# A change to a kernel

A Trainium2 kernel in Tile for eight cores. Each change is traced through the code before it is run; then its result is given, and at the end why.

## The inputs

From the reference program:

~~~python
D_MODEL = 2048
BATCH = 1
SEQ = 512
DEPTH = 1
HEAD_DIM = 128
N_HEADS = D_MODEL // HEAD_DIM
DIFF_HEADS = N_HEADS // 4
FOX_HEADS = (N_HEADS - DIFF_HEADS) // 2
SB_HEADS = N_HEADS - DIFF_HEADS - FOX_HEADS
DIFF_QK_DIM = HEAD_DIM // 2
FOX_W = FOX_HEADS * HEAD_DIM
SB_W = SB_HEADS * HEAD_DIM
DIFF_W = DIFF_HEADS * HEAD_DIM
DIFF_QK_W = DIFF_HEADS * 2 * DIFF_QK_DIM
MIX_W = FOX_W + SB_W + DIFF_W
SPLIT_SIZES = (FOX_W, FOX_W, FOX_W, FOX_W,
               SB_W, SB_W, SB_W, SB_W,
               DIFF_QK_W, DIFF_QK_W, DIFF_W, DIFF_W,
               FOX_HEADS)
VALUE_COLS = (False, False, True, False,
              False, False, True, False,
              False, False, True, False,
              False)
IN_W = sum(SPLIT_SIZES)
Q_BLOCK = 128
DEEPNORM_ALPHA = (2 * DEPTH) ** 0.25
DEEPNORM_BETA = (8 * DEPTH) ** -0.25
LN_EPS = 1e-5
SUBLN_EPS = 1e-5
NEG_INF = -1e30
kernel_name = "hybrid_fox_stickbreak_diffattn_deepnorm"
def setup_float32(seed: int = 0) -> dict:
    key = jax.random.key(0)
    ks = jax.random.split(key, 8)
    x = jax.random.normal(ks[0], (BATCH, SEQ, D_MODEL), jnp.float32)
    col_scale = jnp.concatenate([
        jnp.full((n,), DEEPNORM_BETA if is_v else 1.0, jnp.float32)
        for n, is_v in zip(SPLIT_SIZES, VALUE_COLS)])
    w_in = jax.random.normal(ks[1], (DEPTH, D_MODEL, IN_W), jnp.float32) * (D_MODEL ** -0.5) * col_scale
    b_f = jax.random.uniform(ks[2], (DEPTH, FOX_HEADS), jnp.float32, 1.0, 5.0)
    diff_lambda = 0.1 * jax.random.normal(ks[3], (DEPTH, 4, DIFF_QK_DIM), jnp.float32)
    diff_subln_g = 1.0 + 0.02 * jax.random.normal(ks[4], (DEPTH, HEAD_DIM), jnp.float32)
    w_out = jax.random.normal(ks[5], (DEPTH, MIX_W, D_MODEL), jnp.float32) * (MIX_W ** -0.5) * DEEPNORM_BETA
    ln_g = 1.0 + 0.02 * jax.random.normal(ks[6], (DEPTH, D_MODEL), jnp.float32)
    ln_b = 0.02 * jax.random.normal(ks[7], (DEPTH, D_MODEL), jnp.float32)
    return {"x": x, "w_in": w_in, "b_f": b_f, "diff_lambda": diff_lambda,
            "diff_subln_g": diff_subln_g, "w_out": w_out, "ln_g": ln_g, "ln_b": ln_b}
def setup_float32(seed=0):
    import zlib
    import numpy as np
    out = dict(_drawn_inputs(seed))
    spreads = {}
    factors = {'b_f': 26.68, 'diff_lambda': 8.0, 'diff_subln_g': 32.197, 'ln_g': 7.761, 'ln_b': 7.89}
    for name, (base, spread) in spreads.items():
        noise = np.random.default_rng([zlib.crc32(name.encode()), seed]).standard_normal(out[name].shape)
        drawn = base * np.exp(spread * noise) if base else spread * noise
        out[name] = __import__('jax').numpy.asarray(drawn.astype(out[name].dtype))
    for name, factor in factors.items():
        out[name] = (out[name] * factor).astype(out[name].dtype)
    return out
def setup_inputs():
    return {k: jnp.asarray(v).astype(jnp.bfloat16) for k, v in setup_float32(0).items()}
~~~

## The kernel

This version passes the check below.

~~~python
import math
import numpy as np
import concourse.bass as bass
from concourse import mybir
BF = mybir.dt.bfloat16
F32 = mybir.dt.float32
ALU = mybir.AluOpType
ACT = mybir.ActivationFunctionType
AX = mybir.AxisListType
GROUPS = [list(range(8))]
CORES = ("core_a", "core_b", "hbm")
BIG = 1e30
ALPHA = 2.0 ** 0.25
LAM_INIT = 0.8 - 0.6 * math.exp(0.0)
def input_shard_spec():
    return {
        "w_out": (None, None, CORES),
        "ln_g": (None, CORES),
        "ln_b": (None, CORES),
    }
def kernel(tc, ins, outs):
    nc = tc.nc
    out = outs[0]
    x = ins["x"][0]
    w_in = ins["w_in"][0]
    pid = nc.partition_id()
    kind_idx = (pid * 11) >> 5
    def within(v, hi):
        return nc.s_assert_within(v, 0, hi, skip_runtime_bounds_check_because="pid is in range(8)")
    slopes = nc.inline_tensor(
        np.array([[0, 0]] * 6 + [[2.0 ** -2, 2.0 ** -4], [2.0 ** -6, 2.0 ** -8]], dtype=np.float32), name="slopes")
    from contextlib import ExitStack
    with ExitStack() as es:
        cp = es.enter_context(tc.sbuf_pool(name="const", bufs=1))
        wk = es.enter_context(tc.sbuf_pool(name="work", bufs=3))
        pp = es.enter_context(tc.psum_pool(name="ps", bufs=8))
        def bank(dt=F32):
            return pp.tile([128, 512 if dt == F32 else 1024], dt, name="bank", tag="bank")
        wv = w_in.rearrange("(k p) c -> p k c", p=128)
        xv = x.rearrange("(a p) d -> p a d", p=128)
        xT = cp.tile([128, 16, 512], BF, name="xT")
        chunks = [(0, 2), (2, 4), (4, 8), (8, 12), (12, 16)]
        wg = cp.tile([128, 16, 258], BF, name="wg")
        wqk = cp.tile([128, 16, 2, 256], BF, name="wqk")
        wvv = cp.tile([128, 16, 256], BF, name="wvv")
        wo = cp.tile([128, 16, 256], BF, name="wo")
        xres = cp.tile([128, 4, 256], BF, name="xres")
        lng = cp.tile([128, 256], BF, name="lng")
        lnb = cp.tile([128, 256], BF, name="lnb")
        bfb = cp.tile([128, 2], BF, name="bfb")
        slp = cp.tile([128, 2], F32, name="slp")
        lpb = cp.tile([128, 4, 64], BF, name="lpb")
        sgb = cp.tile([128, 128], BF, name="sgb")
        base = pid * 256 + kind_idx * 2304
        step = 768 - (kind_idx >> 1) * 256
        cols = [within(base + step * s_ if s_ else base, 8192 - 256) for s_ in range(4)]
        p3 = pid & 3
        fcol = (p3 - ((p3 + 1) >> 2)) * 2
        def xload(k0, k1):
            nc.sync.dma_start_transpose(out=xT[:, k0:k1, :], in_=x[:, k0 * 128:k1 * 128])
        def wload(eng, k0, k1):
            ks = slice(k0, k1)
            for s_ in range(2):
                eng.dma_start(out=wqk[:, ks, s_, :], in_=wv[:, ks, bass.ds(cols[s_], 256)])
        xload(0, 2)
        xload(2, 4)
        wload(nc.scalar, 0, 2)
        xload(4, 8)
        wload(nc.scalar, 2, 4)
        xload(8, 12)
        wload(nc.scalar, 4, 8)
        xload(12, 16)
        wload(nc.scalar, 8, 12)
        wload(nc.scalar, 12, 16)
        nc.sync.dma_start(out=bfb[:], in_=ins["b_f"][0:1, bass.ds(within(fcol, 4), 2)].to_broadcast([128, 2]))
        nc.sync.dma_start(out=slp[:], in_=slopes[bass.ds(within(pid, 7), 1), :].to_broadcast([128, 2]))
        nc.sync.dma_start(out=lpb[:].rearrange("p a b -> p (a b)"), in_=ins["diff_lambda"].rearrange("o a b -> o (a b)").to_broadcast([128, 256]))
        nc.sync.dma_start(out=sgb[:], in_=ins["diff_subln_g"][0:1, :].to_broadcast([128, 128]))
        nc.sync.dma_start(out=wg[:, 0:8, 0:256], in_=wv[:, 0:8, bass.ds(cols[3], 256)])
        nc.sync.dma_start(out=wg[:, :, 256:258], in_=wv[:, :, bass.ds(within(fcol + 8192, 8196), 2)])
        nc.sync.dma_start(out=wg[:, 8:16, 0:256], in_=wv[:, 8:16, bass.ds(cols[3], 256)])
        nc.sync.dma_start(out=wvv[:, 0:8, :], in_=wv[:, 0:8, bass.ds(cols[2], 256)])
        nc.sync.dma_start(out=wvv[:, 8:16, :], in_=wv[:, 8:16, bass.ds(cols[2], 256)])
        nc.sync.dma_start(out=wo[:], in_=ins["w_out"][0].rearrange("(k p) c -> p k c", p=128))
        nc.sync.dma_start(out=xres[:], in_=xv[:, :, bass.ds(within(pid * 256, 1792), 256)])
        nc.sync.dma_start(out=lng[:], in_=ins["ln_g"][0:1, :].to_broadcast([128, 256]))
        nc.sync.dma_start(out=lnb[:], in_=ins["ln_b"][0:1, :].to_broadcast([128, 256]))
        ident = cp.tile([128, 128], BF, name="ident")
        identf = cp.tile([128, 128], F32, name="identf")
        nc.gpsimd.memset(identf[:], 1.0)
        nc.gpsimd.affine_select(out=identf[:], in_=identf[:], compare_op=ALU.is_equal, fill=0.0, base=0, pattern=[[-1, 128]], channel_multiplier=1)
        nc.vector.tensor_copy(ident[:], identf[:])
        mqk = cp.tile([128, 128], BF, name="mqk")
        nc.gpsimd.memset(mqk[:], 0.0)
        nc.gpsimd.affine_select(out=mqk[:], in_=mqk[:], compare_op=ALU.is_ge, fill=BIG, base=0, pattern=[[-1, 128]], channel_multiplier=1)
        m01 = cp.tile([128, 128], BF, name="m01")
        nc.gpsimd.memset(m01[:], 1.0)
        nc.gpsimd.affine_select(out=m01[:], in_=m01[:], compare_op=ALU.is_gt, fill=0.0, base=0, pattern=[[1, 128]], channel_multiplier=-1)
        ntri = cp.tile([128, 128], BF, name="ntri")
        nc.gpsimd.memset(ntri[:], -1.0)
        nc.gpsimd.affine_select(out=ntri[:], in_=ntri[:], compare_op=ALU.is_ge, fill=0.0, base=0, pattern=[[-1, 128]], channel_multiplier=1)
        nones = cp.tile([128, 128], BF, name="nones")
        nc.vector.memset(nones[:], -1.0)
        sel = cp.tile([2, 2, 128], F32, name="sel")
        nc.gpsimd.memset(sel[:], -1.0)
        nc.gpsimd.affine_select(out=sel[:], in_=sel[:], compare_op=ALU.is_equal, fill=0.0, base=0, pattern=[[-1, 2], [0, 128]], channel_multiplier=1)
        ones2 = cp.tile([2, 512], F32, name="ones2")
        nc.vector.memset(ones2[:], 1.0)
        zero = cp.tile([128, 512], BF, name="zero")
        nc.vector.memset(zero[:], 0.0)
        epsc = cp.tile([128, 1], F32, name="epsc")
        nc.vector.memset(epsc[:], 1e-5)
        it = cp.tile([128, 512], F32, name="it")
        nc.gpsimd.iota(it[:], pattern=[[1, 512]], base=0, channel_multiplier=0, allow_small_or_imprecise_dtypes=True)
        Bt = [cp.tile([128, 512], F32, name=f"Bt{h}") for h in range(2)]
        sg4 = cp.tile([128, 2, 128], F32, name="sg4")
        for h in range(2):
            nc.gpsimd.tensor_scalar(out=Bt[h][:], in0=it[:], scalar1=slp[:, h:h + 1], scalar2=-1.0, op0=ALU.mult, op1=ALU.mult)
            nc.gpsimd.affine_select(out=Bt[h][:, 384:512], in_=Bt[h][:, 384:512], compare_op=ALU.is_ge, fill=BIG, base=0, pattern=[[-1, 128]], channel_multiplier=1)
        for h in range(2):
            nc.gpsimd.tensor_scalar(out=sg4[:, h, :], in0=sgb[:], scalar1=1.0 - LAM_INIT, scalar2=None, op0=ALU.mult)
        mine = [cp.tile([128, 2, 128], BF, name=f"mine{j}") for j in range(4)]
        allo = [cp.tile([128, 8, 2, 128], BF, name=f"allo{j}") for j in range(4)]
        st = [cp.tile([128, 6], F32, name=f"st{j}") for j in range(4)]
        allst = [cp.tile([128, 8, 6], F32, name=f"allst{j}") for j in range(4)]
        fin = [cp.tile([128, 256], BF, name=f"fin{j}") for j in range(4)]
        allfin = [cp.tile([128, 8, 256], BF, name=f"allfin{j}") for j in range(4)]
        def arm(cc, kind, root):
            sems = cc.sems
            npd = 2 if kind == "diff" else 1
            qs = {"fox": -(128 ** -0.5), "sb": 128 ** -0.5, "diff": -(64 ** -0.5)}[kind]
            nc.scalar.preload_act_table_set("natural_log_exp_and_others")
            Bb = [wk.tile([128, 512], F32, name=f"B{h}", bufs=1) for h in range(2)] if kind == "fox" else Bt
            qT, kT = [], []
            for h in range(2):
                qT.append(wk.tile([128, 512], BF, name=f"qT{h}", bufs=1))
                kT.append(wk.tile([128, 512], BF, name=f"kT{h}", bufs=1))
                nc.scalar.mul(qT[h][:], qk[0, h][:], qs)
                nc.vector.tensor_copy(kT[h][:], qk[1, h][:])
            if kind == "diff":
                pr = wk.tile([128, 2, 64], F32, name="pr", bufs=1)
                lpv = lpb[:].rearrange("p (a b) d -> p a b d", b=2)
                nc.vector.tensor_mul(pr[:], lpv[:, :, 0, :], lpv[:, :, 1, :])
                ls = wk.tile([128, 2], F32, name="ls", bufs=1)
                nc.vector.tensor_reduce(out=ls[:], in_=pr[:], axis=AX.X, op=ALU.add)
                nc.scalar.activation(ls[:], ls[:], ACT.Exp)
                nlam = wk.tile([128, 1], F32, name="nlam", bufs=1)
                nc.vector.tensor_scalar(out=nlam[:], in0=ls[:, 0:1], scalar1=ls[:, 1:2], scalar2=-1.0, op0=ALU.subtract, op1=ALU.mult)
                nc.vector.tensor_scalar(out=nlam[:], in0=nlam[:], scalar1=-LAM_INIT, scalar2=None, op0=ALU.add)
            ng = 258 if kind == "fox" else 256
            gsb = wk.tile([128, 4, 258], F32, name="gsb", bufs=1)
            def gproj(a):
                ps = bank()
                for k in range(16):
                    nc.tensor.matmul(ps[:, 0:ng], xT[:, k, a * 128:(a + 1) * 128], wg[:, k, 0:ng], start=k == 0, stop=k == 15)
                    if k < 15:
                        yield
                if a % 2 == 0:
                    nc.scalar.copy(gsb[:, a, 0:ng], ps[:, 0:ng])
                else:
                    nc.vector.tensor_copy(gsb[:, a, 0:ng], ps[:, 0:ng])
                nc.gpsimd.tensor_scalar(out=gc[:, a, :], in0=gsb[:, a, 0:256], scalar1=-40.0, scalar2=None, op0=ALU.max)
            gs = wk.tile([128, 4, 256], F32, name="gs", bufs=1)
            gc = wk.tile([128, 4, 256], F32, name="gc", bufs=1)
            def silu(a):
                nc.scalar.activation(gc[:, a, :], gc[:, a, :], ACT.Exp, scale=-1.0)
                nc.scalar.activation(gc[:, a, :], gc[:, a, :], ACT.Ln, bias=1.0)
                nc.scalar.activation(gc[:, a, :], gc[:, a, :], ACT.Exp, scale=-1.0)
                nc.gpsimd.tensor_mul(gs[:, a, :], gc[:, a, :], gsb[:, a, 0:256])
                if kind == "diff":
                    nc.gpsimd.tensor_mul(gs[:, a, :], gs[:, a, :], sg4[:].rearrange("p c d -> p (c d)"))
            vs = wk.tile([128, 4, 256], BF, name="vs", bufs=1)
            def vproj(a):
                ps = bank()
                for k in range(16):
                    nc.tensor.matmul(ps[:, 0:256], xT[:, k, a * 128:(a + 1) * 128], wvv[:, k, :], start=k == 0, stop=k == 15)
                    if k < 15:
                        yield
                nc.vector.tensor_copy(vs[:, a, :], ps[:, 0:256])
            Y = {}
            def out1(i):
                y = bank()
                for c in range(8):
                    for h in range(2):
                        nc.tensor.matmul(y[:, 0:256], allo[i][:, c, h, :], wo[:, 2 * c + h, :], start=c + h == 0, stop=c + h == 8)
                        if c + h < 8:
                            yield
                t = wk.tile([128, 256], F32, name="t", bufs=4)
                nc.vector.scalar_tensor_tensor(out=t[:], in0=xres[:, i, :], scalar=ALPHA, in1=y[:, 0:256], op0=ALU.mult, op1=ALU.add)
                nc.vector.bn_stats(st[i][:], t[:])
                inc = cc.remote_dma_broadcast_einops(allst[i][:], st[i][:], remote_sem=sems[4 + i], repeat="R p f -> S p R f")
                cc.wait_inc(sems[4 + i], inc, acquire=[allst[i][:]])
                Y[i] = t
            if kind == "fox":
                fills = [gproj(0), gproj(1), vproj(0), gproj(2), vproj(1), gproj(3), vproj(2), vproj(3)]
            elif kind == "diff":
                fills = [gproj(0), vproj(0), gproj(1), vproj(1), gproj(2), gproj(3), vproj(2), vproj(3)]
            else:
                fills = [gproj(0), vproj(0), gproj(1), vproj(1), gproj(2), vproj(2), gproj(3), vproj(3)]
            fills += [out1(i) for i in range(4)]
            sent = set()
            def fill(n):
                while n and fills and not (len(fills) <= 4 and 4 - len(fills) not in sent):
                    n -= 1
                    try:
                        next(fills[0])
                    except StopIteration:
                        fills.pop(0)
            def out2(i):
                t = Y[i]
                ag = wk.tile([128, 2], F32, name="ag", bufs=4)
                nc.vector.bn_aggr(ag[:], allst[i][:].rearrange("p a b -> p (a b)"))
                rs = wk.tile([128, 1], F32, name="rs", bufs=4)
                nc.scalar.activation(rs[:], ag[:, 1:2], ACT.Ln, bias=epsc[:])
                nc.scalar.activation(rs[:], rs[:], ACT.Exp, scale=-0.5)
                nc.vector.scalar_tensor_tensor(out=t[:], in0=t[:], scalar=ag[:, 0:1], in1=lng[:], op0=ALU.subtract, op1=ALU.mult)
                nc.vector.scalar_tensor_tensor(out=fin[i][:], in0=t[:], scalar=rs[:], in1=lnb[:], op0=ALU.mult, op1=ALU.add)
                w = 4 if root else 256
                if root:
                    nc.scalar.dma_start(out=out[0, i * 128:(i + 1) * 128, 0:256], in_=fin[i][:])
                inc = cc.remote_dma_broadcast_einops(allfin[i][:, :, 0:w], fin[i][:, 0:w], remote_sem=sems[8 + i], repeat="R p f -> S p R f")
                cc.wait_inc(sems[8 + i], inc, acquire=[allfin[i][:]])
                if root:
                    nc.sync.dma_start(out=out[0, i * 128:(i + 1) * 128, 256:2048].rearrange("p (r f) -> p r f", r=7), in_=allfin[i][:, 1:8, :])
            U = {}
            def Smm(u):
                h, i = u % 2, u // 2
                n = 128 * (i + 1)
                qsl = slice(i * 128, (i + 1) * 128)
                if kind == "sb":
                    z = bank()
                    for kb in range(i + 1):
                        nc.tensor.matmul(z[:, kb * 128:(kb + 1) * 128], kT[h][:, kb * 128:(kb + 1) * 128], qT[h][:, qsl], start=True, stop=True, skip_group_check=True)
                    U[u] = z
                    return
                U[u] = []
                for c in range(npd):
                    dsl = slice(c * 64, (c + 1) * 64) if kind == "diff" else slice(0, 128)
                    s = bank()
                    nc.tensor.matmul(s[:, 0:n], qT[h][dsl, qsl], kT[h][dsl, 0:n], start=True, stop=kind == "diff", skip_group_check=True)
                    if kind == "fox":
                        nc.tensor.matmul(s[:, n - 128:n], ident[:], mqk[:], start=False, stop=True, skip_group_check=True)
                    U[u].append(s)
            def Ssoft(u):
                h, i = u % 2, u // 2
                n = 128 * (i + 1)
                if kind == "sb":
                    z = U[u]
                    e = wk.tile([128, 512], F32, name="L", bufs=4)
                    nc.vector.tensor_scalar(out=e[:, 0:n], in0=z[:, 0:n], scalar1=40.0, scalar2=None, op0=ALU.min)
                    nc.scalar.activation(e[:, 0:n], e[:, 0:n], ACT.Exp)
                    nc.scalar.activation(e[:, 0:n], e[:, 0:n], ACT.Ln, bias=1.0)
                    U[u] = (z, e)
                    return
                Ps = []
                den = wk.tile([128, 2], F32, name="den", bufs=8)
                for c, s in enumerate(U[u]):
                    L = wk.tile([128, 512], F32, name="L", bufs=4)
                    mn = wk.tile([128, 1], F32, name="mn", bufs=4)
                    nc.vector.tensor_tensor_reduce(L[:, 0:n], s[:, 0:n], Bb[h][:, 512 - n:512] if kind == "diff" else Bb[h][:, 0:n], 1.0, 3.0e38, ALU.add, ALU.min, mn[:])
                    P = wk.tile([128, 512], BF, name="P", bufs=8)
                    nc.scalar.activation(P[:, 0:n], L[:, 0:n], ACT.Exp, bias=mn[:], scale=-1.0, accum_out=den[:, c:c + 1])
                    Ps.append(P)
                U[u] = (Ps, den)
            def M(u):
                h, i = u % 2, u // 2
                n = 128 * (i + 1)
                if kind == "sb":
                    z, e = U[u]
                    sp = wk.tile([128, 512], BF, name="spb", bufs=4)
                    nc.vector.tensor_max(sp[:, 0:n], z[:, 0:n], e[:, 0:n])
                    nc.vector.tensor_mul(sp[:, n - 128:n], sp[:, n - 128:n], m01[:])
                    U[u] = (z, sp)
                    return
                Ps, den = U[u]
                rd = wk.tile([128, 2], F32, name=f"rd{u}", bufs=1)
                nc.vector.reciprocal(rd[:, 0:1], den[:, npd - 1:npd])
                A = Ps[0]
                if kind == "diff":
                    e2 = wk.tile([128, 1], F32, name=f"e2{u}", bufs=1)
                    nc.vector.scalar_tensor_tensor(out=e2[:], in0=den[:, 0:1], scalar=1e-5, in1=den[:, 0:1], op0=ALU.mult, op1=ALU.mult)
                    r1 = wk.tile([128, 1], F32, name="r1", bufs=4)
                    nc.vector.scalar_tensor_tensor(out=r1[:], in0=rd[:, 0:1], scalar=nlam[:], in1=den[:, 0:1], op0=ALU.mult, op1=ALU.mult)
                    A = wk.tile([128, 128], BF, name="dg", bufs=4)
                    nc.vector.tensor_scalar(out=A[:], in0=ident[:], scalar1=r1[:], scalar2=None, op0=ALU.mult)
                    A = (Ps, A)
                U[u] = (A, e2 if kind == "diff" else rd)
            def T(u):
                h, i = u % 2, u // 2
                n = 128 * (i + 1)
                pt = wk.tile([128, 512], BF, name="pt", bufs=8)
                if kind == "sb":
                    z, sp = U[u]
                    nc.tensor.matmul(z[:, 0:n], ntri[:], sp[:, 0:n], start=False, stop=i == 0, skip_group_check=True)
                    for k2 in range(1, i + 1):
                        for kb in range(k2):
                            nc.tensor.matmul(z[:, kb * 128:(kb + 1) * 128], nones[:], sp[:, k2 * 128:(k2 + 1) * 128], start=False, stop=k2 == i, skip_group_check=True)
                    nc.scalar.activation(pt[:, 0:n], z[:, 0:n], ACT.Exp)
                    nc.gpsimd.tensor_mul(pt[:, n - 128:n], pt[:, n - 128:n], m01[:])
                    U[u] = (pt, None)
                    return
                A, rd = U[u]
                tp = bank(F32 if kind == "diff" else BF)
                for kb in range(i + 1):
                    ks = slice(kb * 128, (kb + 1) * 128)
                    if kind == "diff":
                        (P0, P1), dg = A
                        nc.tensor.matmul(tp[:, ks], P0[:, ks], ident[:], start=True, stop=False, skip_group_check=True)
                        nc.tensor.matmul(tp[:, ks], P1[:, ks], dg[:], start=False, stop=True, skip_group_check=True)
                    else:
                        nc.tensor.transpose(tp[:, ks], A[:, ks], ident[:])
                if kind == "diff" and h == 0:
                    nc.vector.tensor_copy(pt[:, 0:n], tp[:, 0:n])
                else:
                    nc.scalar.copy(pt[:, 0:n], tp[:, 0:n])
                U[u] = (pt, rd)
            OG = {}
            def PV(i):
                op = bank()
                for h in range(2):
                    pt, rd = U[2 * i + h]
                    for kb in range(i + 1):
                        nc.tensor.matmul(op[:, h * 128:(h + 1) * 128], pt[:, kb * 128:(kb + 1) * 128], vs[:, kb, h * 128:(h + 1) * 128], start=kb == 0, stop=kb == i, skip_group_check=True)
                OG[i] = op
            def R(i):
                op = OG[i]
                ss = None
                if kind == "diff":
                    sq = wk.tile([128, 256], F32, name="sq")
                    ss = wk.tile([128, 2], F32, name="ss", bufs=4)
                    for h in range(2):
                        nc.scalar.activation(sq[:, h * 128:(h + 1) * 128], op[:, h * 128:(h + 1) * 128], ACT.Square, accum_out=ss[:, h:h + 1])
                    for h in range(2):
                        nc.scalar.activation(ss[:, h:h + 1], ss[:, h:h + 1], ACT.Ln, scale=1.0 / 128, bias=U[2 * i + h][1][:])
                    nc.scalar.activation(ss[:], ss[:], ACT.Exp, scale=-0.5)
                OG[i] = (op, ss)
            def G(i):
                op, ss = OG[i]
                og = wk.tile([128, 256], BF, name="og")
                if kind == "sb":
                    nc.vector.tensor_mul(og[:], op[:, 0:256], gs[:, i, :])
                for h in range(2):
                    hs = slice(h * 128, (h + 1) * 128)
                    rd = U[2 * i + h][1]
                    if kind == "fox":
                        nc.vector.scalar_tensor_tensor(out=og[:, hs], in0=op[:, hs], scalar=rd[:, 0:1], in1=gs[:, i, hs], op0=ALU.mult, op1=ALU.mult)
                    elif kind == "diff":
                        nc.vector.scalar_tensor_tensor(out=og[:, hs], in0=op[:, hs], scalar=ss[:, h:h + 1], in1=gs[:, i, hs], op0=ALU.mult, op1=ALU.mult)
                OG[i] = og
            def O(i):
                og = OG[i]
                tp = bank(BF)
                for h in range(2):
                    nc.tensor.transpose(tp[:, h * 128:(h + 1) * 128], og[:, h * 128:(h + 1) * 128], ident[:])
                if kind == "diff":
                    nc.vector.tensor_copy(mine[i][:].rearrange("p a b -> p (a b)"), tp[:, 0:256])
                else:
                    nc.scalar.copy(mine[i][:].rearrange("p a b -> p (a b)"), tp[:, 0:256])
                inc = cc.remote_dma_broadcast_einops(allo[i][:].rearrange("p r a b -> p r (a b)"), mine[i][:].rearrange("p a b -> p (a b)"), remote_sem=sems[i], repeat="R p f -> S p R f")
                cc.wait_inc(sems[i], inc, acquire=[allo[i][:]])
                sent.add(i)
            F = {}
            if kind == "fox":
                crow = wk.tile([2, 512], F32, name="crow", bufs=1)
            def FA(a):
                uf = wk.tile([128, 2], F32, name="uf", bufs=2)
                nc.vector.scalar_tensor_tensor(out=uf[:], in0=gsb[:, a, 256:258], scalar=-1.0, in1=bfb[:], op0=ALU.mult, op1=ALU.subtract)
                au = wk.tile([128, 2], F32, name="au", bufs=2)
                nc.vector.tensor_scalar(out=au[:], in0=uf[:], scalar1=40.0, scalar2=None, op0=ALU.min)
                nc.scalar.activation(au[:], au[:], ACT.Exp)
                nc.scalar.activation(au[:], au[:], ACT.Ln, bias=1.0)
                spf = wk.tile([128, 2], F32, name="spf", bufs=2)
                nc.vector.tensor_max(spf[:], uf[:], au[:])
                F[a] = spf
            def FB(a):
                rps = bank()
                nc.tensor.transpose(rps[0:2, 0:128], F[a][:], identf[:])
                cs = slice(a * 128, (a + 1) * 128)
                nc.vector.tensor_tensor_scan(out=crow[:, cs], data0=ones2[:, 0:128], data1=rps[0:2, 0:128], initial=crow[:, a * 128 - 1:a * 128] if a else 0.0, op0=ALU.mult, op1=ALU.add)
            def FC(a):
                bps = bank()
                cs = slice(a * 128, (a + 1) * 128)
                for h in range(2):
                    nc.tensor.matmul(bps[:, h * 128:(h + 1) * 128], sel[:, h, :], crow[:, cs], start=True, stop=True, skip_group_check=True)
                for h in range(2):
                    nc.scalar.copy(Bb[h][:, cs], bps[:, h * 128:(h + 1) * 128])
            if kind == "fox":
                fill(16)
                FA(0)
                fill(8)
                FB(0)
                fill(6)
                FC(0)
            else:
                fill(10)
            ml = 2 if kind == "diff" else 1
            nf = {"fox": 14, "sb": 14, "diff": [11, 12, 13, 14, 16, 17, 17, 18]}[kind]
            ns = {2: 0, 4: 1, 6: 2, 8: 3}
            for t in range(8 if kind == "diff" else ml + 11):
                if t < 8:
                    Smm(t)
                    if kind == "diff":
                        Ssoft(t)
                if t >= ml + 4 and (t - ml) % 2 == 0:
                    G((t - ml - 4) // 2)
                if ml <= t < 8 + ml:
                    M(t - ml)
                if ml + 1 <= t < ml + 9:
                    T(t - ml - 1)
                pi = t - ml - 3
                pi = pi // 2 if pi >= 0 and pi % 2 == 0 and pi < 8 else None
                gi = t - ml - 4
                gi = gi // 2 if gi >= 0 and gi % 2 == 0 else None
                if pi is not None:
                    PV(pi)
                n = (nf[t] if kind == "diff" else nf) if t < 8 else min(8, max(0, 16 * (len(fills) - (4 if t < 10 else 3))))
                n0 = n * 5 // 8
                fa = (t + 1) // 2 if kind == "fox" and t in (1, 3, 5) else 0
                if fa:
                    FA(fa)
                fill(n0)
                if gi is not None and kind != "diff":
                    O(gi)
                if t < 8 and kind != "diff":
                    Ssoft(t)
                if fa:
                    FB(fa)
                if pi is not None:
                    R(pi)
                if t in ns and t < 8:
                    silu(ns[t])
                fill(n - n0)
                if fa:
                    FC(fa)
                if gi is not None and kind == "diff":
                    O(gi)
                if t == 8:
                    silu(3)
            if kind == "diff":
                G(1)
                M(6)
                T(5)
                silu(3)
                fill(4)
                O(1)
                M(7)
                T(6)
                fill(4)
                T(7)
                PV(2)
                R(2)
                G(2)
                fill(6)
                PV(3)
                R(3)
                O(2)
                G(3)
                fill(10)
                O(3)
            def done(i):
                while len(fills) > 3 - i:
                    fill(1)
            done(0)
            out2(0)
            done(1)
            done(2)
            out2(1)
            done(3)
            out2(2)
            out2(3)
        warm = bank()
        for _ in range(8):
            nc.tensor.matmul(warm[:], zero[:, 0:128], zero[:], start=True, stop=True)
        qk = {(s_, h): bank() for h in range(2) for s_ in range(2)}
        for k in range(16):
            for (s_, h), t in qk.items():
                nc.tensor.matmul(t[:], wqk[:, k, s_, h * 128:(h + 1) * 128], xT[:, k, :], start=k == 0, stop=k == 15)
        shared = [t[:] for t in allo + allst + allfin]
        with tc.collective(replica_groups=GROUPS, shared_outs=shared, sems=12) as cc:
            for idx in tc.Switch(kind_idx + ((pid + 7) >> 3), 4):
                with tc.manual_schedule(engines={mybir.EngineType.PE, mybir.EngineType.Activation, mybir.EngineType.DVE}):
                    arm(cc, ("fox", "fox", "sb", "diff")[idx], idx == 0)
~~~

## The check

Each version is built for the chip and then run in the instruction-level simulator with its race detector on. The run must end, and the outputs must be finite and agree with the reference within bounds. A version can fail by a data race, a semaphore race, a deadlock, NaN or inf, wrong values, a read of memory that it has not written, or a refusal by the build. The simulator fills memory that was never written with NaN and refuses most reads of bytes that still belong to an earlier tile. Tile gives a tile its slot at its first write; tiles of one tag take their slots in the order in which the code first writes them, while other ready work may be reordered; a deadlock over slots is found when the kernel is built.

## Change 1, to the kernel above

~~~diff
--- before.py
+++ after.py
@@ -33,9 +33,12 @@
     with ExitStack() as es:
         cp = es.enter_context(tc.sbuf_pool(name="const", bufs=1))
         wk = es.enter_context(tc.sbuf_pool(name="work", bufs=3))
-        pp = es.enter_context(tc.psum_pool(name="ps", bufs=8))
+        pp = es.enter_context(tc.psum_pool(name="ps", bufs=4))
+        sps = es.enter_context(tc.psum_pool(name="sps", bufs=4))
         def bank(dt=F32):
             return pp.tile([128, 512 if dt == F32 else 1024], dt, name="bank", tag="bank")
+        def sbank():
+            return sps.tile([128, 512], F32, name="sbank", tag="sbank")
         wv = w_in.rearrange("(k p) c -> p k c", p=128)
         xv = x.rearrange("(a p) d -> p a d", p=128)
         xT = cp.tile([128, 16, 512], BF, name="xT")
@@ -228,7 +231,7 @@
                 n = 128 * (i + 1)
                 qsl = slice(i * 128, (i + 1) * 128)
                 if kind == "sb":
-                    z = bank()
+                    z = sbank()
                     for kb in range(i + 1):
                         nc.tensor.matmul(z[:, kb * 128:(kb + 1) * 128], kT[h][:, kb * 128:(kb + 1) * 128], qT[h][:, qsl], start=True, stop=True, skip_group_check=True)
                     U[u] = z
@@ -236,7 +239,7 @@
                 U[u] = []
                 for c in range(npd):
                     dsl = slice(c * 64, (c + 1) * 64) if kind == "diff" else slice(0, 128)
-                    s = bank()
+                    s = sbank()
                     nc.tensor.matmul(s[:, 0:n], qT[h][dsl, qsl], kT[h][dsl, 0:n], start=True, stop=kind == "diff", skip_group_check=True)
                     if kind == "fox":
                         nc.tensor.matmul(s[:, n - 128:n], ident[:], mqk[:], start=False, stop=True, skip_group_check=True)
@@ -399,7 +402,7 @@
             for t in range(8 if kind == "diff" else ml + 11):
                 if t < 8:
                     Smm(t)
-                    if kind == "diff":
+                    if True:
                         Ssoft(t)
                 if t >= ml + 4 and (t - ml) % 2 == 0:
                     G((t - ml - 4) // 2)
@@ -421,7 +424,7 @@
                 fill(n0)
                 if gi is not None and kind != "diff":
                     O(gi)
-                if t < 8 and kind != "diff":
+                if False:
                     Ssoft(t)
                 if fa:
                     FB(fa)
@@ -471,7 +474,7 @@
         warm = bank()
         for _ in range(8):
             nc.tensor.matmul(warm[:], zero[:, 0:128], zero[:], start=True, stop=True)
-        qk = {(s_, h): bank() for h in range(2) for s_ in range(2)}
+        qk = {(s_, h): sbank() for h in range(2) for s_ in range(2)}
         for k in range(16):
             for (s_, h), t in qk.items():
                 nc.tensor.matmul(t[:], wqk[:, k, s_, h * 128:(h + 1) * 128], xT[:, k, :], start=k == 0, stop=k == 15)
~~~

### Trace

1. The diff, in order.
 - Hunk 1: pool `ps` goes from 8 to 4 bufs. A new PSUM pool `sps` has 4 bufs, with `sbank()` giving a [128,512] F32 tile under tag "sbank".
 - Hunk 2: the `sb` score tile `z` moves to `sbank()`.
 - Hunk 3: the fox and diff score tiles `s` move to `sbank()`.
 - Hunk 4: `Ssoft(t)` follows `Smm(t)` at once for every kind.
 - Hunk 5: the later `Ssoft(t)` is off.
 - Hunk 6: the four `qk` accumulators move to `sbank()`.

2. Space. An F32 tile of 512 columns is 2048 bytes, one bank; the BF form of `bank` is 1024 × 2 = 2048 bytes. Four plus four banks are the 8 that the Trainium skill's PSUM page gives per partition. No matmul output exceeds one bank. This fits exactly.

3. Can `z` run out of its four slots in sb? `z_u` is first written by `Smm(u)` at t = u. It is read by `Ssoft(u)` at t = u, read by `tensor_max` in `M(u)` at t = u+1, accumulated into by `T(u)` at t = u+2 (ml = 1), and last read there by `nc.scalar.activation(pt[:, 0:n], z[:, 0:n], ACT.Exp)`.
 - At t = 2, z0, z1 and z2 are live.
 - At t = 4, `Smm(4)` finds z2 and z3 live; z0 ended at t = 2 and z1 at t = 3.
 - At t = 7, z5, z6 and z7 are live.
 The peak is three of four.

4. Fox and diff in `sps`. Fox writes one `s` per u, and the `tensor_tensor_reduce` issued directly behind it is the last read. Diff writes two per u, again read at once. With four slots, `Smm(u)` in diff needs only the reads of u−2. No DVE read that frees a slot stands behind an instruction needing a later score.

5. `qk` fills all four `sps` slots when `arm` begins. Does `Smm(0)` find one? `qk` is last read by `nc.scalar.mul(qT[h][:], qk[0, h][:], qs)` and `nc.vector.tensor_copy(kT[h][:], qk[1, h][:])`, at the head of every arm, before the first `Smm`. `Smm(0)` reads `qT` and `kT`, so it already follows the head-0 pair, and the head-1 pair waits on no score. Within one arm there is no cycle.
 One doubt remains: the `qk` tiles are created outside `tc.Switch` and read in all four arms. If a slot returned only after the last arm, `sps` would have none inside the first arm, whereas the old pool of 8 kept four spare. The printed lines do not show how a release is placed around the Switch. This remains a risk, not a finding.

6. Can `ps` with four slots block in fox? Its tiles are `warm`, a fill's accumulator, `T`'s `tp`, `op`, `O`'s `tp`, `rps` and `bps`. Initially `fill(16)` completes `gproj(0)`; `fill(8)` and `fill(6)` bring the step count to 30.
 - At t = 1 there is one fill open, then `rps`, then `bps`, each read by DVE or ACT directly after its write.
 - At t = 4 there are an open fill, `tp` (copied at once) and `op0`: three.
 - At t = 5, `G(0)` is issued before `T(3)` and frees `op0`. Then `tp`, `O(0)`'s tile, `rps` and `bps` come one after another, with at most one fill beside them.

7. The fox tail. Steps reach 128 at the end of t = 6, completing the eight projections. At t = 7, `sent` holds 0, so `out1(0)` runs 14 of its 16 steps. At t = 8 and 9, n is min(8, 16·(4−4)) = 0, so `y` remains open across `O(1)`, `T(6)`, `PV(2)`, `T(7)` and `O(2)`. That is five later tiles, more than the pool holds. Does strict rotation bite? Tile takes slots from a free pool at first write, so the live count decides: at t = 9, `G(2)` is ahead of `T(7)`, leaving `y` plus one `tp` at a time. At t = 10, `y` and `op3` are live until the fill finishes. Three is the most.

8. Sb and diff in `ps`. Sb holds one fill, `op` and `O`'s tile: three. Its fill count is 10 + 8·14 = 122 after t = 7, reaches 128 during t = 8, and `vs` block 3 is ready before `PV(3)` at t = 10. Diff holds a fill, one `tp`, and `op`. In its tail `G(2)` is issued before `PV(3)`, so `op2` goes before `op3` needs the space. At most four are live, counting a `tp` still being copied.

9. The moved `Ssoft` in fox reads `Bb[h][:, 0:n]`. Are those columns written? `FC(0)` precedes the loop and serves u = 0, 1. `FC(1)` at the end of t = 1 serves u = 2, 3; `FC(2)` at t = 3 serves u = 4, 5; `FC(3)` at t = 5 serves u = 6, 7. At t = 5, `Ssoft(5)` reads columns 0:384 while `FC(3)` writes 384:512. The move stays behind each needed writer.

10. The moved `Ssoft` in the work pool. `L` has 4 bufs, and in sb `e` lives from t = u to `M(u)` at t = u+1: two. `P` has 8 and in fox lives to t = u+2. `den` has 8, with its reads in `M`. `M(t-1)` still runs after `Ssoft(t-1)`, and `T` still follows `M`. In sb `Ssoft` reads `z` before `T` adds to it, as the arithmetic requires. The values computed are unchanged.

11. New neighbours. On DVE, `Ssoft(t)` now stands ahead of `G`. It waits for `Smm(t)`, whose slot in `sps` does not depend on `op`, and in fox for the `FC` writes of step 9, so no cycle closes between `G` and the scores. On ACT, its Exp precedes `T`'s reads and waits only on DVE's reduction or clamp. Two live tiles never share a bank, and Tile orders two engines' accesses within one, so the Trainium skill's bank collision between engines is not opened. In sb, `start=True` on blocks of one bank clears bits but not data. Could later sums overwrite? Within one `z` all block writes end before `T`; each block's write sets its own columns' bits after its clear. A later block's start does clear earlier blocks' bits by the PSUM page, which is a question the chip would pose equally to the passing order; the diff adds no matmul and alters no order inside that bank.

12. Forecast: banks fit, live counts stay within four in both pools, and every moved read follows its writer. The riskiest new access is `Smm(0)` taking a `qk` slot; the `nc.scalar.mul` and `nc.vector.tensor_copy` lines close it inside each arm. The remaining risk is a slot deadlock at build from the Switch. A pass is more likely.

Verdict before the run: it passes the check (chance of passing: 64 in 100).

### Result

The version deadlocked.

~~~text
concourse.bass_interp.DeadlockException: Deadlock detected!
Tile sbank_368 (needed by I-369, InstMatmult from kernel.py::243) is waiting for a slot of tag 'sbank' (without tag= or offset=, a tile's tag is its name) of pool 'sps' (bufs=4); all of that tag's slots are held by sbank_228, sbank_229, sbank_230, sbank_231.
If the tiles on a line above must be live at the same time, raise bufs= for their tag or give some of them another tag.
Core 0, ins I-370, InstMatmult from kernel.py::245 deadlocked waiting for instruction I-369, InstMatmult from kernel.py::243 to start in instruction I-370
Core 0, ins I-374, InstCustomDveAnt from kernel.py::263 deadlocked waiting for instruction I-370, InstMatmult from kernel.py::245 to complete in instruction I-374
Core 0, ins I-376, InstActivation from kernel.py::265 deadlocked waiting for instruction I-374, InstCustomDveAnt from kernel.py::263 to complete in instruction I-376
Core 0, ins I-377, InstMatmult from kernel.py::158 deadlocked waiting for instruction I-370, InstMatmult from kernel.py::245 to start in instruction I-377
Core 0, ins I-378, InstMatmult from kernel.py::158 deadlocked waiting for instruction I-377, InstMatmult from kernel.py::158 to start in instruction I-378
Core 0, ins I-379, InstTensorCopy from kernel.py::164 deadlocked waiting for instruction I-378, InstMatmult from kernel.py::158 to complete in instruction I-379
Core 0, ins I-379, InstTensorCopy from kernel.py::164 deadlocked waiting for instruction I-374, InstCustomDveAnt from kernel.py::263 to start in instruction I-379
Core 0, ins I-380, InstTensorScalarPtr from kernel.py::165 deadlocked waiting for instruction I-379, InstTensorCopy from kernel.py::164 to complete in instruction I-380
Core 0, ins I-382, InstMatmult from kernel.py::179 deadlocked waiting for instruction I-378, InstMatmult from kernel.py::158 to start in instruction I-382
Core 0, ins I-383, InstMatmult from kernel.py::179 deadlocked waiting for instruction I-382, InstMatmult fro
~~~

## Trying a fix

The message says that `sbank_368`, a fox score tile of core 0, waits for one of four `sps` slots held by `sbank_228` to `sbank_231`. Those four consecutive tiles, made before it, are likely the `qk` accumulators. Step 5 left this risk open: `qk` is made outside `tc.Switch` and read in the arms, so its slots do not return within the arm. Change 1 caused it by moving `qk` to `sbank()`, where it fills the pool; eight shared banks had left four spare. A repair has to end every PSUM read of `qk` before the Switch. Resizing the pools would not do: `qk` leaves four banks, while sb needs three for scores and at least two for a fill and `op`. F32 copies in SBUF keep the arm's values and both pools.

~~~diff
--- before.py
+++ after.py
@@ -479,4 +479,8 @@
             for (s_, h), t in qk.items():
                 nc.tensor.matmul(t[:], wqk[:, k, s_, h * 128:(h + 1) * 128], xT[:, k, :], start=k == 0, stop=k == 15)
+        for (s_, h), t in list(qk.items()):
+            stage = cp.tile([128, 512], F32, name=f"qks{s_}{h}")
+            nc.vector.tensor_copy(stage[:], t[:])
+            qk[s_, h] = stage
         shared = [t[:] for t in allo + allst + allfin]
         with tc.collective(replica_groups=GROUPS, shared_outs=shared, sems=12) as cc:
~~~

The four accumulators are last read before the Switch, so `sps` enters each arm with four free slots, and at most three scores are live in code order. The arm reads unrounded F32 copies, so its values stay the same. The copies add 8 KiB per partition to a total near 175 KiB, under about 208. The remaining risk is a tight `ps` count in some arm, or a release that still falls behind the Switch; both look small. Chance of passing: 87 in 100.

The patched version passed the check.

The pass confirms that the wait went with the late PSUM reads of `qk`; no chip ran it. The patch cures the fault for the check. "A repair has to end every PSUM read of `qk` before the Switch" is too strong: the scores only had to get banks without waiting for `qk`'s release. It gives up 8 KiB per partition and the arms' direct reads of PSUM. Both pools and the moved `Ssoft` stay.

## Why change 1 failed

A tile's release depends on all its accessors, and the reads of `qk` in the later arms are accessors too. So the copies at the head of the arm being ordered cannot return a slot of `qk`. 4 − 4 = 0 slots remain for `Smm(0)`, and the later arms' reads stand behind it. In the passing kernel the same four tiles lay in a pool of 8, so scores and the other accumulators shared the four left.

On a chip. The build stops while the instructions are being ordered, so no program exists and nothing reaches a chip.

The trace in hindsight. Step 5 went wrong. It saw that `qk` "fills all four `sps` slots when `arm` begins", then concluded "Within one arm there is no cycle", and step 12 repeated that the two reads "close it inside each arm". Both assume that the reads of the traced arm free a slot. The loop `for idx in tc.Switch(...)` calls `arm` four times on the same `qk`, so reads are still to come in three more arms. The step stated this as a doubt and called it only a risk.

Step 11 is also false where it says that the slot of `Smm(t)` "does not depend on `op`": the slots that `qk` holds wait for reads in later arms, which stand behind this arm's `G`. Step 4 is false where it says that no DVE read that frees a slot stands behind an instruction needing a later score, since the later arms' `tensor_copy` reads do. Step 3 counts `z` alone and leaves out the four slots that `qk` still holds. Step 12's "live counts stay within four in both pools" is false for `sps`, where `qk` and the first score make five.

The failing run did not test the `ps` counts of steps 7 and 8. The patched version passed with the same four `ps` slots, so no slot deadlock hid there. Step 9's order of `FC` and `Ssoft` holds in the code.

To carry over. When a change splits a pool and moves tiles written before a Switch and read in its arms into the smaller one, count them as held through every arm, and check that `bufs` leaves a slot for tiles first written inside the arms.
